# A change to a kernel

A Trainium2 kernel in Tile. Each change is traced through the code before it is run; then its result is given, and at the end why.

## The inputs

From the reference program:

~~~python
D_MODEL = 1024
BATCH = 1
SEQ = 1024
DEPTH = 2
DEC_BATCH = 8
DEC_SEQ = 8
PAST_LEN = 2048
PAGE_SIZE = 128
N_A_LAYERS = DEPTH // 2
D_MIX = D_MODEL
D_MEM = D_MODEL // 4
D_MAIN = D_MIX - D_MEM
MEM_HEADS = 4
MEM_HEAD_DIM = D_MEM // MEM_HEADS
MEM_TOKENS = 256
S5_GROUP_CH = 16
S5_GROUPS = D_MAIN // S5_GROUP_CH
S5_STATE = 64
S5_CHUNK = 128
FOX_HEAD_DIM = 64
FOX_HEADS = D_MAIN // FOX_HEAD_DIM
Q_BLOCK = 128
D_FF = 4 * D_MODEL
RMS_EPS = 1e-6
NEG_INF = -1e30
kernel_name = "yoco_s5_fox_hybrid_step"
~~~

## The kernel

This version passes the check below. Parts that the changes do not touch are left out, as marked.

~~~python
import math
from contextlib import ExitStack, nullcontext
import concourse.bass as bass
import concourse.tile as tile
from concourse import mybir
from concourse._compat import with_exitstack
F32 = mybir.dt.float32
F32R = mybir.dt.float32r
I32 = mybir.dt.int32
AF = mybir.ActivationFunctionType
ALU = mybir.AluOpType
AX = mybir.AxisListType
PSUM = bass.MemoryType.PSUM
# ... lines 14 to 16 left out
NC = len(CH)
CN = 272
# ... lines 19 to 38 left out
def yoco_step(ctx: ExitStack, tc: tile.TileContext, I, O, upto=99, dbg=None):
    nc = tc.nc
    V, S, G, PE, SY = nc.vector, nc.scalar, nc.gpsimd, nc.tensor, nc.sync
# ... lines 42 to 54 left out
    class Place:
        def __init__(self, area, lo, hi):
            self.t, self.o, self.hi = area, lo, hi
        def words(self, n):
            self.o += n
            assert self.o <= self.hi, (self.o, self.hi)
            return Place(self.t, self.o - n, self.o)
        def sub(self, o, n):
            assert self.o + o + n <= self.hi
            return Place(self.t, self.o + o, self.o + o + n)
        def at(self, shape, dt=F32):
            n = math.prod(shape[1:])
            assert self.o + n <= self.hi, (shape, self.o, self.hi)
            return shaped(self.t.tile[0:shape[0], self.o:self.o + n], shape, dt)
        def __call__(self, shape, dt=F32):
            return self.words(math.prod(shape[1:])).at(shape, dt)
        def ring(self, n, size):
            return Ring([self.words(size) for _ in range(n)])
    class Ring:
        def __init__(self, places):
            self.p, self.i = places, 0
        def __call__(self, shape, dt=F32):
            self.i += 1
            return self.p[(self.i - 1) % len(self.p)].at(shape, dt)
# ... lines 79 to 113 left out
        SY.dma_start(out=t, in_=I[name])
# ... lines 115 to 123 left out
    sq0 = flex.words(3 * 768)
    sq = Ring([sq0.sub(768 * i, 768) for i in range(3)])
    rs0 = flex.words(3 * 384)
    rsr = Ring([rs0.sub(384 * i, 384) for i in range(3)])
    nt0 = flex.words(4 * 432)
    nt = Ring([nt0.sub(432 * i, 432) for i in range(4)])
# ... lines 130 to 151 left out
    def mm(out, a, b, first, last):
        PE.matmul(out, a, b, start=first, stop=last)
# ... lines 154 to 204 left out
        V.tensor_tensor(t, rs, rs, op=ALU.mult)
        V.scalar_tensor_tensor(t, ps[:, :w], EPS, t, op0=ALU.add, op1=ALU.mult)
        V.tensor_scalar(t, t, -0.5, 1.5, op0=ALU.mult, op1=ALU.add)
        V.tensor_tensor(rs, rs, t, op=ALU.mult)
# ... lines 209 to 223 left out
        V.tensor_scalar(t, t, MAGIC, None, op0=ALU.subtract)
        V.scalar_tensor_tensor(x, t, -LN2_H, x, op0=ALU.mult, op1=ALU.add)
        V.scalar_tensor_tensor(x, t, -LN2_L, x, op0=ALU.mult, op1=ALU.add)
        V.tensor_scalar(ni, t, 127.0, None, op0=ALU.add)
        V.tensor_scalar(ni, ni, 23, None, op0=ALU.logical_shift_left)
# ... lines 229 to 231 left out
        V.scalar_tensor_tensor(out, out, 1.0, ni.bitcast(F32), op0=ALU.add, op1=ALU.mult)
    def after(ins):
        return tc.issue_after(ins.ins) if ins else nullcontext()
# ... lines 235 to 243 left out
    def out_proj(ys, w, hs, done, ins=None):
        Pq[:] = phase_mlp()
        more = [Pq[i].sub(WT * j, WT).at([128, 8, 128], F32R) for i in (2, 3) for j in range(2)]
# ... lines 247 to 279 left out
    def operands(b11, b12, b21, b22, extra, put, which=(0, 1, 2, 5, 6)):
# ... lines 281 to 298 left out
    def weight_ops(src, cells, sh, more=False):
# ... lines 300 to 303 left out
        SY.dma_start(out=raw, in_=src[0])
# ... lines 305 to 312 left out
        at = turn["at"]
        r = [wr[j].at([128, 2, *sh], F32R) for j in at]
# ... lines 315 to 318 left out
        if more:
            r.append(wr[turn["free"]].at([128, 2, *sh], F32R))
            put(7, a21)
        G.tensor_tensor(a22, a21, a22, op=ALU.add)
        G.tensor_tensor(a21, a11, a21, op=ALU.subtract)
        G.tensor_tensor(a11, a22, a11, op=ALU.subtract)
# ... lines 325 to 327 left out
        G.tensor_tensor(a12, a12, a11, op=ALU.subtract)
# ... lines 329 to 331 left out
    def seven(lhs, rhs, nk, gs, tmp, out):
        s1, u2, u4 = (t[:, gs] for t in tmp)
        def product(i):
            n = turn["bank"] = (turn["bank"] + 1) % 3
            v = shaped(banks[:, 1024 * n:1024 * n + 1024], [128, 2, 512], F32)[:, :, 0:CN]
            for g in range(gs.start, gs.stop):
                for k in range(nk):
                    mm3(v[:, g], *lhs(i, k), *rhs(i, g, k), k == 0, k == nk - 1)
            return v[:, gs]
        S.activation(s1, product(0), AF.Copy)
        yield
        V.tensor_tensor(u2, product(1), s1, op=ALU.add)
# ... lines 344 to 346 left out
        V.tensor_tensor(u4, product(3), u2, op=ALU.add)
# ... lines 348 to 350 left out
        V.tensor_tensor(u2, p, u2, op=ALU.add)
# ... lines 352 to 356 left out
    def by_turns(*seqs):
        for _ in zip(*seqs):
            tick()
    def mlp_norm(h, c, gi):
        w = CH[c][1]
        last = c == NC - 1
        s1 = rms_sums(h, w)
        SY.dma_start(out=hmid[c], in_=h)
        x = h
        def rest():
            rs = rms_scale(s1, w)
            if last:
# ... lines 369 to 371 left out
            else:
                V.tensor_tensor(x, h, rs[:, None, :].broadcast_to([128, 8, w]), op=ALU.mult)
# ... lines 374 to 381 left out
            if last:
# ... lines 383 to 389 left out
            elif not last:
                operands(*b, nt0.at([128, 4, w]), put, (1, 5))
                held.append(lambda: operands(*b, None, put, (6,)))
            else:
# ... lines 394 to 396 left out
                held.append(lambda: operands(*b, setA[0].at([128, 4, w]), put, (1, 6)))
        defer(2, rest)
    def mlp(l, hs, done, each=None):
        sh = [128, 2, CN]
        tmps = Ring([setA[i].sub(544 * j, 544) for i, j in
                     ((3, 0), (2, 0), (1, 1), (3, 1), (2, 1), (1, 2), (1, 3), (3, 2), (3, 3), (1, 0))])
        first = Ring([setA[i].sub(544 * j, 544) for i, j in
                      ((0, 0), (0, 1), (0, 2), (0, 3), (1, 2), (1, 3), (1, 0))])
        hl = Ring([setA[i].sub(1088 * j, 1088) for i, j in ((2, 1), (0, 0), (0, 1))])
        hl4 = [hl.p[i] for i in (0, 1, 2, 0)]
        late = []
        def up_weights(j, more=False):
# ... lines 409 to 411 left out
        hring = Ring(hplace)
        residual = setC[0]
        loads = []
        def load_on(to, src):
            with after(loads[-1]) if loads else nullcontext():
                loads.append(SY.dma_start(out=to, in_=src))
        def to_hidden(j, q):
# ... lines 419 to 423 left out
            if b < 7:
                operands(q[0][0], q[0][1], q[1][0], q[1][1], tmps(sh), put)
                return
            for (m, n), place in zip(((0, 0), (1, 1), (0, 1), (1, 0)), hl4):
# ... lines 428 to 432 left out
                if late:
                    load_operands(late.pop(0))
# ... lines 435 to 438 left out
        def next_operands(b):
            t = [hring([128, 2, 2, 2 * CN], F32R) for _ in range(7)]
# ... lines 441 to 447 left out
        for n, j in enumerate(jorder):
            take = tmps if n else first
            tmp = [take(sh) for _ in range(3)]
            q = [[take(sh) for _ in range(2)] for _ in range(2)]
            for gs in (slice(0, 1), slice(1, 2)) if n < 2 else (slice(0, 2),):
                if n == 0 and gs.start:
                    continue
                def out(m, n, ps, u):
                    x = q[m][n][:, gs]
# ... lines 457 to 459 left out
                by_turns(seven(lambda i, k: (W[i][:, 0, k, :], W[i][:, 1, k, :]),
                               lambda i, g, k: (xop(i, g)[:, 0, k, :], xop(i, g)[:, 1, k, :]), 4, gs, tmp, out))
# ... lines 462 to 476 left out
            else:
# ... lines 478 to 480 left out
                late[:] = [(4, 5, 6)]
                hl4 = [hl.p[1], hl.p[0], hl.p[2], setA[1].sub(1088, 1088)]
# ... lines 483 to 485 left out
        small = joined([sq0, rs0])
        tmps = Ring([small.sub(544 * i, 544) for i in range(6)])
        for b in range(7):
# ... lines 489 to 494 left out
            for d in range(2):
                if b + d:
                    W = down_weights(b, d)
                def down(e):
# ... lines 499 to 505 left out
                    return seven(lambda i, k: (W[i][:, 0, e, k, :], W[i][:, 1, e, k, :]),
                                 lambda i, g, k: tuple(ops[i][:, k, x, CN * g:CN * g + CN] for x in range(2)),
                                 2, slice(0, 2), [tmps(sh) for _ in range(3)], out)
# ... lines 509 to 511 left out
                for e in range(2):
                    m0 = 4 * d + 2 * e
                    by_turns(down(e))
                    if 0 < b < 5:
                        for m in range(m0, m0 + 2):
                            hc = hs[b - 1][:, m, :]
                            G.tensor_tensor(hc, hc, hr[:, m, :], op=ALU.add)
        ebank = Banks([0, 1, 2, 3, 4, 5, 6])
        hc = []
        for k in range(4):
            t = Pq[k].at([128, 2, T], F32R)
            SY.dma_start(out=t.bitcast(F32), in_=hcnv[k])
            hc.append(t)
        W = [wall(I["w_down"][l, 7, i], [128, 4, 256]) for i in range(4)]
        for c, (t0, w) in enumerate(CH):
            for m in range(8):
                H, L = W[m // 2]
                ms = slice(128 * (m % 2), 128 * (m % 2) + 128)
                ps = ebank([128, 512])
                for k in range(4):
                    x = hc[k][:, :, t0:t0 + w]
                    mm3(ps[:, :w], H[:, k, ms], L[:, k, ms], x[:, 0, :], x[:, 1, :], k == 0, k == 3)
                r = hs[c][:, m, :]
# ... lines 535 to 537 left out
            done(hs[c], c)
# ... lines 539 to 544 left out
    hscr = [dt_(f"hscr{c}", [128, 8, w]) for c, (_, w) in enumerate(CH)]
# ... lines 546 to 555 left out
    def make_ev_qmem(l, first, ring):
        def ev(i, c, ps, w):
            t = ring([128, w])
            S.activation(t, ps, AF.Copy, scale=0.125)
            SY.dma_start(out=qmscr[l][:, i - first, CH[c][0]:CH[c][0] + w], in_=t)
        return ev
    def mem_attn(l, pf, pr, mb, oring, ys_to=None, extra=None):
        kb0, qr0, qf0, pw0 = pr.words(2048), pr.words(1024), pf.words(512), pf.words(3072)
        kb = [kb0.sub(1024 * i, 1024).at([128, 2, 512], F32R) for i in range(2)]
        qr = Ring([qr0.sub(256 * i, 256) for i in range(4)])
        qfr = Ring([qf0.sub(256 * i, 256) for i in range(2)])
        prr = Ring([pw0.sub(1024 * i, 1024) for i in range(2)])
        kt, vt = (pw0.sub(2048 + 512 * i, 512).at([128, 2, 256]) for i in range(2))
        SY.dma_start(out=kt, in_=mkscr[l])
        SY.dma_start(out=vt, in_=mvscr[l])
        G.memset(kb0.at([128, 2048], F32R).bitcast(F32), 0.0)
        for e in range(2):
            es = slice(64 * e, 64 * e + 64)
            cs = slice(256 * e, 256 * e + 256)
            split(kb[0][es, :, cs], kb[1][es, :, cs], kt[es])
        if extra:
            kvr = [extra.words(512) for _ in range(8)]
            sp, qs, qb = (x.at(d) for x, d in ((pw0.sub(2048, 512), [128, 2, 2, 128]), (kvr[7], [128, 2, 64]),
                                              (pf.words(512), [128, 8, 2, 32])))
        else:
            kvr = [pw0.sub(512 * i, 512) for i in (0, 1, 2, 3, 5)]
            ys, qb = pf([128, 2, 64]), pw0.sub(2048, 512).at([128, 8, 2, 32])
            sp, qs = qf0.at([128, 2, 2, 128]), qr0.at([128, 2, 64], F32R).bitcast(F32)
        kvr = Ring(kvr)
        so = sp.rearrange("p b m k -> p (b m k)")[:, 0:256]
        def samples():
            SY.dma_start(out=qs, in_=qmscr[l][:, :, 1024:1088])
            G.memset(qb, 0.0)
            for a in range(2):
                for e in range(2):
                    es = slice(64 * e, 64 * e + 64)
                    h = 2 * a + e
                    G.tensor_copy(qb[es, :, a, 8 * h:8 * h + 8],
                                  qs[es, a, :].rearrange("p (s n) -> p n s", s=8))
# ... lines 595 to 602 left out
            for g in range(2):
                ps = mb([128, 256])
                for a in range(2):
                    for n in range(4):
                        mm(ps[32 * n:32 * n + 32, :], qb[:, 4 * g + n, a, :], kc[4 * g + n][:, a, :], a == 0, a == 1)
                load_next(4)
                st = stats([128, 12])
                V.tensor_reduce(st[:, 0:1], ps, axis=AX.X, op=ALU.max, negate=True)
# ... lines 611 to 619 left out
                for n in range(4):
                    for m in range(2):
                        mm(po[32 * n:32 * n + 32, :], sp[:, 1, m, 32 * n:32 * n + 32], vc[4 * g + n][:, m, :],
# ... lines 623 to 628 left out
                for a in range(2):
                    for e in range(2):
                        es = slice(64 * e, 64 * e + 64)
                        src = tp[es, a, :, 2 * a + e, :]
                        to = [x.rearrange("p (s n) -> p n s", s=8)[:, 4 * g:4 * g + 4, :] for x in (
                            [x[es, 6 + a, SAM] for x in ys_to] if ys_to else [ys[es, a, :]])]
# ... lines 635 to 642 left out
        for b in range(8):
            qf = qfr([128, 2, 128])
            SY.dma_start(out=qf, in_=qmscr[l][:, :, 128 * b:128 * b + 128])
            qh = [qr([128, 2, 128], F32R) for _ in range(2)]
            split(qh[0], qh[1], qf)
            o = oring([128, 2, 128])
            for a in range(2):
# ... lines 650 to 653 left out
                V.tensor_reduce(st[:, 0:2], ps, axis=AX.X, op=ALU.max, negate=True)
                pw = prr([128, 2, 4, 128])
                p = pw[:, 0].rearrange("p (e t) m -> p e (t m)", e=2)
# ... lines 657 to 662 left out
                for i in range(4):
                    PE.transpose(tp[:, i, :], pw[:, 0, i, :], ident)
                if a:
                    S.activation(pw[:, 1], tp, AF.Copy)
                else:
                    V.tensor_copy(pw[:, 1], tp)
                po = mb([128, 128])
                for m in range(2):
                    for e in range(2):
                        h = 2 * a + e
                        mm(po[64 * e:64 * e + 64, :], vt[:, m, 64 * h:64 * h + 64], pw[:, 1, 2 * e + m, :],
                           m == 0, m == 1)
                S.activation(o[:, a, :], po, AF.Copy)
                if a:
                    SY.dma_start(out=ymscr[l][:, :, 128 * b:128 * b + 128], in_=o)
                if extra and b > 1:
                    next(sm, None)
                yield
        for _ in sm:
            yield
    def load_ym(l, c, w=None):
        xH, xL = pair(c)
        t0, w = CH[c][0], w or CH[c][1]
        t = sq([128, 2, w])
        SY.dma_start(out=t, in_=ymscr[l][:, :, t0:t0 + w])
        split(xH[:, 6:8, 0:w], xL[:, 6:8, 0:w], t)
    ones_m = top([128, 128])
    V.memset(ones_m, 1.0 / 1024.0)
    epst, hpi, one1 = top([128, 1]), top([128, 1]), top([128, 1])
    V.memset(epst, EPS)
    V.memset(hpi, math.pi / 2)
# ... lines 694 to 702 stand in the diff
    prm, tg, jg = pp([128, 72]), pp([128, 9]), pp([128, 24])
    SY.dma_start(out=prm, in_=I["s5_alog"])
    gains = const("gains", [128, 6, 8])
    dmas = []
    def halves(srcs, Hs, Ls, shape=(128, 4, 256), raws=wf[2:4]):
        r = []
        for kh in range(2):
            raw, H, L = raws[kh].at(shape), Hs[kh].at(shape, F32R), Ls[kh].at(shape, F32R)
            dmas.append(SY.dma_start(out=raw, in_=srcs[kh]))
            split(H, L, raw, G if kh else V)
            r.append((H, L))
        return r
    def mem_load(Hs, Ls):
        return zip(*halves([I["memT"][:, 4 * kh:4 * kh + 4, :] for kh in range(2)], Hs, Ls))
    mH, mL = mem_load(wr[4:6], wr[6:8])
    SY.dma_start(out=tg, in_=I["tgrid"])
    SY.dma_start(out=jg, in_=I["jgrid"])
    ident = const("ident", [128, 128])
    causal = const("causal", [128, 128])
    def mem_keys(l, e):
        return [wtwo(I["w_mk"][l, m], [128, 8, 128], e) for m in range(2)]
    def mem_keys_of(l, kvring, wk):
        kt = kvring([128, 2, 256])
        for m in range(2):
# ... lines 727 to 731 left out
            S.activation(kt[:, m, :], ps[:, :256], AF.Copy)
        SY.dma_start(out=O["mkT"][l], in_=kt)
        SY.dma_start(out=mkscr[l], in_=kt)
    def mem_values_of(l, kvring, wv):
        vt = kvring([128, 2, 256])
        for mt in range(2):
            ps = dbank([128, 512])
            sl = slice(128 * mt, 128 * mt + 128)
            for k in range(8):
                a, b = k // 4, k % 4
                mm3(ps[:, :256], mH[a][:, b, sl], mL[a][:, b, sl],
                    wv[a][0][:, b, :], wv[a][1][:, b, :], k == 0, k == 7)
            S.activation(vt[:, mt, :], ps[:, :256], AF.Copy)
        SY.dma_start(out=O["mv"][l], in_=vt)
        SY.dma_start(out=mvscr[l], in_=vt)
# ... lines 747 to 752 left out
    wide = Ring([nt0.sub(768 * i, 768) for i in range(2)])
    def norm0(c):
        w = CH[c][1]
        ps = nbank([128, 512])
        for i in range(4):
            t = wide([128, 2, w])
            S.activation(t, hx[c][:, 2 * i:2 * i + 2, :], AF.Square)
            for j in range(2):
                mm(ps[:, :w], ones_m, t[:, j, :], i + j == 0, i + j == 4)
# ... lines 762 to 765 left out
    wk1 = halves([I["w_mk"][1, m] for m in range(2)],
                 *([x.sub(1024 * i, 1024) for i in range(2)] for x in rest_), [128, 8, 128], wf[0:2])
    after_x = dmas[-1]
    wv = halves([I["w_mv"][0, kh] for kh in range(2)],
                *([x.sub(3072, 1024), x.sub(4096, 1024)] for x in rest_))
    hx += [load_x(c, after_x) for c in range(1, NC)]
    kvr = Ring([u3.sub(0, 512), u3.sub(512, 512)])
    norm0(0)
    mem_keys_of(0, kvr, wk)
    wv1 = halves([I["w_mv"][1, kh] for kh in range(2)], [rest_[0].sub(2048, 1024), wr[2]],
                 [rest_[1].sub(2048, 1024), wr[3]])
# ... lines 777 to 783 left out
    def trig(e, sin_o, cos_o, grid, wh, wl, ph, t):
        e.tensor_tensor(ph, grid, wh, op=ALU.mult)
        V.tensor_scalar(t, ph, MAGIC, MAGIC, op0=ALU.add, op1=ALU.subtract)
        e.tensor_tensor(ph, ph, t, op=ALU.subtract)
        e.tensor_tensor(t, grid, wl, op=ALU.mult)
        e.tensor_tensor(ph, ph, t, op=ALU.add)
        V.tensor_scalar(t, ph, MAGIC, MAGIC, op0=ALU.add, op1=ALU.subtract)
        e.tensor_tensor(ph, ph, t, op=ALU.subtract)
        V.tensor_scalar(ph, ph, 0.49999997, -0.49999997, op0=ALU.min, op1=ALU.max)
        S.activation(sin_o, ph, AF.Sin, scale=TWO_PI)
        V.scalar_tensor_tensor(t, ph, -1.0, ph, op0=ALU.mult, op1=ALU.max)
        S.activation(cos_o, t, AF.Sin, scale=-TWO_PI, bias=hpi)
    cmask = pp([128, 16])
    SY.dma_start(out=cmask, in_=I["cmask"])
    s5d = pp([128, 6])
    SY.dma_start(out=s5d, in_=I["s5_d"])
# ... lines 800 to 802 left out
    V.tensor_tensor(x1, ar, dt, op=ALU.mult)
    V.tensor_tensor(th, ai, dt, op=ALU.mult)
    V.tensor_scalar(t1, th, 1.0 / TWO_PI, MAGIC, op0=ALU.mult, op1=ALU.add)
    V.tensor_scalar(t1, t1, MAGIC, None, op0=ALU.subtract)
# ... lines 807 to 811 left out
    V.tensor_tensor(t1, th, rhf, op=ALU.subtract)
    wh, wl = tiny(), tiny()
    V.tensor_scalar(t2, rhf, IT_L, None, op0=ALU.mult)
    V.scalar_tensor_tensor(t2, t1, 1.0 / TWO_PI, t2, op0=ALU.mult, op1=ALU.add)
    V.tensor_scalar(t1, rhf, IT_H, None, op0=ALU.mult)
    V.tensor_tensor(wh, t1, t2, op=ALU.add)
    V.tensor_scalar(wh, wh, 24.0, 24.0, op0=ALU.add, op1=ALU.subtract)
    V.tensor_tensor(wl, t1, wh, op=ALU.subtract)
    V.tensor_tensor(wl, wl, t2, op=ALU.add)
    wh8, wl8 = tiny(), tiny()
    V.tensor_scalar(t1, wh, 8.0, None, op0=ALU.mult)
    V.tensor_scalar(t2, t1, MAGIC, MAGIC, op0=ALU.add, op1=ALU.subtract)
    V.tensor_tensor(wh8, t1, t2, op=ALU.subtract)
    V.tensor_scalar(wl8, wl, 8.0, None, op0=ALU.mult)
    sh = [128, 9, 24]
    tgb = tg[:, :, None].broadcast_to(sh)
    def rowb(a):
        return a[:, None, :].broadcast_to(sh)
    are, aim, mag = pp(sh), pp(sh), pp(sh)
    tmp = early([128, 2, 9, 24])
    q1, q2 = tmp[:, 0], tmp[:, 1]
    V.tensor_tensor(q1, tgb, rowb(x1), op=ALU.mult)
    expacc(mag, q1, q2, early([128, 9, 24], I32))
# ... lines 835 to 849 stand in the diff
    trig(V, ts_, tc_, jg[:, None, :].broadcast_to(sh3), wh8[:, :, None].broadcast_to(sh3),
         wl8[:, :, None].broadcast_to(sh3), t3[:, 0], t3[:, 1])
    cr, ci, den = pp([128, 24]), pp([128, 24]), tiny()
    V.tensor_tensor(den, ar, ar, op=ALU.mult)
    V.tensor_tensor(t1, ai, ai, op=ALU.mult)
    V.tensor_tensor(den, den, t1, op=ALU.add)
    V.reciprocal(den, den)
    V.tensor_scalar(t1, are[:, 7, :], 1.0, None, op0=ALU.subtract)
    V.tensor_tensor(cr, t1, ar, op=ALU.mult)
    V.tensor_tensor(t2, aim[:, 7, :], ai, op=ALU.mult)
    V.tensor_tensor(cr, cr, t2, op=ALU.add)
    V.tensor_tensor(cr, cr, den, op=ALU.mult)
    V.tensor_tensor(ci, aim[:, 7, :], ar, op=ALU.mult)
# ... lines 863 to 905 stand in the diff
        def pw(a):
# ... lines 907 to 917 stand in the diff
            for i in range(4):
# ... lines 919 to 946 stand in the diff
        SY.dma_start(out=kscr[q], in_=kp.rearrange("p t c -> p (t c)"))
        M = mring([128, 8, 128], F32R).bitcast(F32)
# ... lines 949 to 969 stand in the diff
            z = zr([128, 8, 34])
            n = 34 if c < NC - 1 else 26
            S.activation(z[:, :, 0:n].rearrange("p s j -> p j s"),
                         ps[:, 0:8 * n].rearrange("p (j s) -> p j s", s=8), AF.Copy)
            if c == NC - 1:
                S.activation(z[:, :, 26:34], ps[:, SAM].rearrange("p (s n) -> p s n", s=8), AF.Copy)
            S.dma_start(out=zscr[q].rearrange("s p j -> p s j")[:, :, 34 * c:34 * c + 34], in_=z)
        dense([I["w_in0"][q0 + i] for i in range(n)], xn, ev_z, wtwo)
        r = []
        for q in range(q0, q0 + n):
            U = uring[q % 3]
            U = U.at([128, 8, 136]) if q % 3 else U.at([128, 8, 136], F32R).bitcast(F32)
            SY.dma_start(out=U, in_=zscr[q].rearrange("s (c g) j -> (s c) g j", g=8))
            r.append(U)
        return r
# ... lines 985 to 991 stand in the diff
            for r in range(2):
                for h in range(2):
                    mm(ps[64 * h:64 * h + 64, r, 136 * pr:136 * pr + 136],
                       P[:, pr, r, 64 * h:64 * h + 64], U[:, 4 * hh + 2 * pr + h, :], True, True)
# ... lines 996 to 1003 stand in the diff
        V.tensor_tensor(B[:, :, :, 0:127], dd, Es[:, None, :, 1:128].broadcast_to(s4), op=ALU.mult)
        G.memset(X[:, :, :, 0:1], 0.0)
        V.tensor_tensor(X[:, 0, :, 1:128], A[:, 0, :, 0:127], B[:, 1, :, 0:127], op=ALU.add)
        V.tensor_tensor(X[:, 1, :, 1:128], A[:, 1, :, 0:127], B[:, 0, :, 0:127], op=ALU.subtract)
        for a in range(2):
            m8 = mag[:, 0, 2 * u + a:2 * u + a + 1].broadcast_to([128, 128])
            for r in range(2):
# ... lines 1011 to 1051 stand in the diff
                us.extend(s5_in(q + 3))
            yield
    left = units()
    for _ in range(QM):
        next(left)
    dense([I["w_in0"][6], I["w_in0"][7]], xn, make_ev_qmem(0, 0, zr), wtwo, each=lambda: next(left, None))
    for _ in left:
        pass
    f1, f2 = nt([128, 2, 24, 9]), nt([128, 2, 24, 9])
    s9 = [128, 2, 24, 9]
    V.tensor_tensor(f1, h9, are[:, 0, :][:, None, :, None].broadcast_to(s9), op=ALU.mult)
    V.tensor_tensor(f2, h9, aim[:, 0, :][:, None, :, None].broadcast_to(s9), op=ALU.mult)
    V.tensor_tensor(d9, d9, f1, op=ALU.add)
    V.tensor_tensor(d9[:, 0], d9[:, 0], f2[:, 1], op=ALU.subtract)
    V.tensor_tensor(d9[:, 1], d9[:, 1], f2[:, 0], op=ALU.add)
    SY.dma_start(out=O["s5f"], in_=d9)
    if upto == 2:
        return
    SY.dma_start(out=bgl, in_=I["b_glu"])
    V.tensor_scalar(bgl, bgl, 0.5, None, op0=ALU.mult)
    pf, pr = phase("glu", 4096, 2048 + 1024 + 1536)
    ga = joined(setA)
    zring = ga.sub(0, 2176).ring(2, 1088)
    extra = ga.words(4096)
    raws = ga.words(6 * 768)
    gring = Ring([raws.sub(384 * i, 384) for i in range(12)])
    wr_ = joined(wr)
    gwp = [wr_.sub(768 * i, 768) for i in range(10)] + [pr.words(768) for _ in range(2)]
    yx = [pair(c) for c in range(NC)]
    gw, gi = [], None
    for i in range(6):
        raw = raws.sub(768 * i, 768).at([128, 6, 128])
        SY.dma_start(out=raw, in_=I["w_glu"][i])
# ... lines 1085 to 1087 left out
        gw.append((H, L))
    for q in range(6):
        zs = zring([128, 8, 136])
        zi = SY.dma_start(out=zs, in_=yscr[q].rearrange("(t c) g j -> (c g) t j", c=16))
        for c in range(NC):
            sl = [x[:, q, :].rearrange("p (t j) -> p t j", t=8) for x in yx[c]]
            split(sl[0], sl[1], zs[:, :, 34 * c:34 * c + 34])
    with after(zi):
        SY.dma_start(out=pidx, in_=I["page_rows"])
        SY.dma_start(out=hrow, in_=I["head_rows"])
# ... lines 1098 to 1104 left out
    def past_sums():
        for i in range(2):
            V.tensor_tensor_scan(fp[i], one1[0:96, :].broadcast_to([96, 1024]), fp[i],
                                 0.0 if i == 0 else fp[0][:, 1023:1024], op0=ALU.mult, op1=ALU.add)
        V.tensor_copy(fe, fp[1][:, 1023:1024])
        for i in range(2):
            V.tensor_scalar(fp[i], fp[i], fe[:, 0:1], None, op0=ALU.subtract)
            SY.dma_start(out=fpast[:, 1024 * i:1024 * i + 1024], in_=fp[i])
    mem = mem_attn(0, pf, pr, Banks([2, 3, 4, 5, 6]), rsr, yx[NC - 1], extra)
    for c, (t0, w) in enumerate(CH):
        if c == 2:
            with after(gi):
                past_rows()
        if c == 3:
            with after(vi):
# ... lines 1120 to 1122 left out
        for m in range(6):
# ... lines 1124 to 1127 left out
            t = nt([128, w])
            y = gring([128, w])
            S.activation(t, ps[:, :w], AF.Tanh, scale=0.5, bias=bgl[:, m:m + 1])
            V.tensor_tensor(y, xH[:, m, :].bitcast(F32), xL[:, m, :].bitcast(F32), op=ALU.add)
            vi = V.scalar_tensor_tensor(y, t, 1.0, y, op0=ALU.add, op1=ALU.mult)
            held.append(y)
# ... lines 1134 to 1143 left out
    hs = [load_x(c, zi) for c in range(NC)]
    for c in range(NC):
        load_ym(0, c, 208 if c == NC - 1 else None)
    out_proj(yx, I["w_out"][0], hs, lambda h, c: mlp_norm(h, c, 2), zi)
# ... lines 1148 to 1152 left out
    sums = [sq.p[2].sub(384 * (c % 2), 384) for c in range(NC)]
    two = Ring(sq.p[0:2])
    def add_square(r, c, m):
# ... lines 1156 to 1159 left out
        else:
            t = nt([128, w])
            S.activation(t, r, AF.Square)
            V.tensor_tensor(a, a, t, op=ALU.add)
    def summed(c):
        w = CH[c][1]
        ps = nbank([128, 512])
        mm(ps[:, :w], ones_m, sums[c].at([128, w]), True, True)
        return ps
    def mlp0_done(h, c):
        SY.dma_start(out=hscr[c], in_=h)
        ps = summed(c)
        def rest():
            w = CH[c][1]
            rs = rms_finish(ps, w, nt([128, w]))
            for i in range(4):
                t, k = two([128, 2, w]), slice(2 * i, 2 * i + 2)
                V.tensor_tensor(t, h[:, k, :], rs[:, None, :].broadcast_to([128, 2, w]), op=ALU.mult)
                split(xn[c][0][:, k, :], xn[c][1][:, k, :], t, (V, G)[i % 2])
        defer(4, rest)
    mlp(0, hs, mlp0_done, add_square)
# ... lines 1181 to 1183 left out
    ev_qm = make_ev_qmem(1, 0, nt)
    def ev_q1(i, c, ps, w):
        t = nt([128, w])
        S.activation(t, ps, AF.Copy, scale=0.125)
        n = min(w, 1024 - CH[c][0])
        SY.dma_start(out=qtscr[i0 + i][:, CH[c][0]:CH[c][0] + n], in_=t[:, 0:n])
# ... lines 1190 to 1195 left out
    flo, fhi = fa.words(3712), fa
    mem = mem_attn(1, Place(flo.t, flo.o, flo.hi), fr.sub(0, 3072), Banks([2, 3, 4, 5, 6]), sq)
# ... lines 1198 to 1204 left out
    for _ in mem:
        pass
    ptr, vring, oring = flo.ring(2, 192), flo.ring(3, 768), flo.ring(1, 256)
    vsr, ver = fr.ring(2, 1024), fr.ring(2, 512)
    sk = joined(setA)
    sring = sk.ring(2, 2048)
    kring = sk.ring(3, 1536)
    qbp = [p.words(768) for p in (fhi, flo)]
# ... lines 1213 to 1216 left out
    vring.p.append(fhi.words(768))
    qs = vring.p[3].at([128, 6, 64])
    for a in range(6):
        SY.dma_start(out=qs[:, a, :], in_=qsscr[a])
    SY.dma_start(out=ptab, in_=I["page_table"].rearrange("(o b) p -> o (b p)", o=1))
    for i in range(2):
        t = qb[i]
        G.memset(t, 0.0)
        for a in range(6):
            for e in range(2):
                es = slice(64 * e, 64 * e + 64)
                o = 8 * ((2 * a + e) % 4)
                G.tensor_copy(t[es, :, a, o:o + 8],
                              qs[es, a, :].rearrange("p (s n) -> p n s", s=8)[:, 4 * i:4 * i + 4, :])
    nphys = I["cache_kT"].shape[0]
    pages = []
    def page(b, j, dst, src):
        with tc.issue_after(pages[-6].ins) if len(pages) >= 6 else nullcontext():
            r = SY.value_load(ptab[0:1, 16 * b + j:16 * b + j + 1], min_val=0, max_val=nphys - 1)
        pages.append(SY.dma_start(out=dst, in_=src[bass.ds(r, 1)].rearrange("o p f -> p (o f)")))
    sbank, obank = Banks([2]), Banks([4])
    def samples_past():
        scs = {}
        def keys(b, u):
# ... lines 1241 to 1248 left out
            for i in range(2):
                for t in range(3):
                    mm(ps[32 * t:32 * t + 32], qb[b // 4][:, b % 4, 2 * t + i, :], kt[:, :, 2 * t + i, :],
                       i == 0, i == 1)
            cs = scs[b][:, 256 * u:256 * u + 256]
            V.tensor_tensor_reduce(cs, ps.rearrange("p a k -> p (a k)"), cs, 1.0, -3.0e38,
                                   ALU.subtract, ALU.max, pmax[:, b, u:u + 1])
        def weights(b):
            V.tensor_reduce(mneg[:, b:b + 1], pmax[:, b, :], axis=AX.X, op=ALU.max, negate=True)
# ... lines 1258 to 1263 left out
        for b in range(8):
            po = obank([96, 256])
            for u in range(8):
# ... lines 1267 to 1270 left out
                pt = ptr([128, 2, 96])
                if u % 2:
                    S.activation(pt, tp[:, :, 0:96], AF.Copy)
                else:
                    V.tensor_copy(pt, tp[:, :, 0:96])
                for j in range(2):
                    vt = vring([128, 768])
                    page(b, 2 * u + j, vt, I["cache_v"])
                    for t in range(3):
                        mm(po[32 * t:32 * t + 32], pt[:, j, 32 * t:32 * t + 32], vt[:, 256 * t:256 * t + 256],
# ... lines 1281 to 1297 left out
    SY.dma_start(out=bfb, in_=I["b_f"])
    for j in range(3):
        W = [wall(I["w_vf"][j, kh], [128, 4, 260], gain=gains[:, 4, 4 * kh:4 * kh + 4]) for kh in range(2)]
        for b in range(9):
            t0 = 128 * b if b < 8 else 960
            ls_ = slice(t0, t0 + 128)
# ... lines 1304 to 1308 left out
            t = nt([128, 256])
            S.activation(t, ps[:, 0:256], AF.Copy)
            V.tensor_copy(lg[:, b, 4 * j:4 * j + 4], ps[:, 256:260])
            cs = slice(256 * j, 256 * j + 256)
# ... lines 1313 to 1323 left out
    V.tensor_tensor(lg, lg, bfb[:, None, :].broadcast_to([128, 9, 12]), op=ALU.add)
    ltt = sq0.at([128, 5, 9, 12])
# ... lines 1326 to 1328 left out
    V.tensor_scalar(lt[2], lt[1], 2.0, None, op0=ALU.add)
    V.reciprocal(lt[2], lt[2])
    V.tensor_tensor(lt[0], lt[1], lt[2], op=ALU.mult)
    V.tensor_tensor(lt[1], lt[0], lt[0], op=ALU.mult)
# ... lines 1333 to 1335 left out
    V.scalar_tensor_tensor(lt[2], lt[2], 1.0, lt[0], op0=ALU.add, op1=ALU.mult)
    V.tensor_scalar(lg, lg, 0.0, None, op0=ALU.min)
    V.scalar_tensor_tensor(lg, lt[2], -2.0, lg, op0=ALU.mult, op1=ALU.add)
    SY.dma_start(out=O["logf"], in_=lg)
    F, FH, NF = (sq0.sub(o, 1024).at([12, 1024], d) for o, d in ((0, F32), (1024, F32R), (1024, F32)))
    tbank = Banks([5, 6, 7])
    for i in range(2):
# ... lines 1343 to 1345 left out
        V.tensor_tensor_scan(F[:, 512 * i:512 * i + 512], one1[0:12, :].broadcast_to([12, 512]),
# ... lines 1347 to 1349 left out
    S.activation(FH, F, AF.Copy)
    V.tensor_tensor(FL, F, FH.bitcast(F32), op=ALU.subtract)
    SY.dma_start(out=fscr[0], in_=NF)
    SY.dma_start(out=fscr[1], in_=F)
    S.activation(NF, NF, AF.Copy, scale=-1.0)
    S.activation(F, F, AF.Copy, scale=-1.0)
    SY.dma_start(out=fscr[2], in_=NF)
    SY.dma_start(out=fscr[3], in_=F)
# ... lines 1358 to 1362 left out
    SY.dma_start(out=cscr, in_=cn.rearrange("p s n -> p (s n)"))
    def ev_k(i, c, ps, w):
        t = nt([128, w])
        S.activation(t, ps, AF.Copy)
        t0 = CH[c][0]
        SY.dma_start(out=O["kT"][:, i, t0:t0 + w], in_=t)
        SY.dma_start(out=ktscr[i][:, t0:t0 + w], in_=t)
    for i in range(6):
        dense([I["w_k"][i]], xn, lambda _, c, ps, w, i=i: ev_k(i, c, ps, w), gained(4), each=lambda: step(RATE[1]))
    hlr = [Ring([x[c].sub(6 * CH[c][1], 512) for c in range(NC)]) for x in (setB, setC)]
    wfl = joined(wf[2:4])
    xring = Ring(wf[0:2])
    pring = Ring([sq0.sub(0, 1024), sq0.sub(1024, 1024), rs0, wfl.words(1024), wfl.words(1024)])
    yr = Ring([nt0.sub(256 * i, 256) for i in range(6)])
# ... lines 1377 to 1379 left out
    for e in range(2):
        a_ = [wr[4 * e + i].at([128, 1024], F32R) for i in range(4)]
        r1, r2 = 64 - 64 * e, 96 - 64 * e
        os_ = slice(64 - 64 * e, 128 - 64 * e)
# ... lines 1384 to 1387 left out
        aug.append((a_, r1, r2))
    def fox_head(a, e, tq, tk):
        t, r1, r2 = aug[e]
        h = 2 * a + e
        es = slice(64 * e, 64 * e + 64)
        for hf in range(2):
            cs = slice(512 * hf, 512 * hf + 512)
            split(t[0][es, cs], t[1][es, cs], tq[es, cs], G)
            split(t[2][es, cs], t[3][es, cs], tk[es, cs], G)
        for i, (d, r) in enumerate(((t[0], r2), (t[1], r2), (t[2], r1), (t[3], r1))):
            SY.dma_start(out=d[r:r + 1, :].bitcast(F32), in_=fscr[i, h:h + 1, :])
    def fox_rows(a, e, b):
        t = aug[e][0]
        L = 128 * b + 128
        qs_ = slice(128 * b, L)
# ... lines 1403 to 1408 left out
        for i, k0 in enumerate(range(0, L, cut)):
# ... lines 1410 to 1415 left out
            V.tensor_reduce(st[:, i:i + 1], ps[:, :n], axis=AX.X, op=ALU.max, negate=True)
            parts.append((ps, k0, n))
# ... lines 1418 to 1427 left out
    def fox_values(a, e, j, p, vs):
        es, os_ = (slice(64 * i, 64 * i + 64) for i in (e, 1 - e))
        for c in range(j + 1):
            tb = tfbank([128, 2, 256])
            for k in range(2):
                for i in range(2):
                    PE.transpose(tb[:, k, 128 * i:128 * i + 128], p[i][:, 2 * c + k, :], ident)
            H, L = (r([128, 2, 256], F32R) for r in hlr)
            split(H, L, tb)
            if c == 0:
                o = ofs([128, 256])
            for k in range(2):
                mm(o, vs[:, 2 * c + k, :], H[:, k, :], c + k == 0, False)
                mm(o, vs[:, 2 * c + k, :], L[:, k, :], False, c == j and k == 1)
            yield
        t, y = yr([128, 256]), yr([128, 256])
        S.activation(t[es], o[os_], AF.Copy)
        V.tensor_tensor(y[es], o[es], t[es], op=ALU.add)
# ... lines 1446 to 1451 left out
    def fox_load(a):
        tq, tk = xring([128, 1024]), xring([128, 1024])
        SY.dma_start(out=tq, in_=qtscr[a])
        SY.dma_start(out=tk, in_=ktscr[a][:, 0:1024])
# ... lines 1456 to 1458 left out
        SY.dma_start(out=v.bitcast(F32), in_=vsplit[:, :, h, :])
# ... lines 1460 to 1482 left out
        for _ in vals:
# ... lines 1484 to 1486 left out
    for _ in past:
# ... lines 1488 to 1495 left out
        SY.dma_start(out=kn[:, a, :], in_=ktscr[a][:, 960:1088])
    SY.dma_start(out=vn, in_=vscr)
    SY.dma_start(out=cb, in_=bass.AP(tensor=cscr.tensor, offset=cscr.offset, ap=[[64, 12], [0, 8], [1, 64]]))
    SY.dma_start(out=cq, in_=cscr.rearrange("h (s n) -> (h s) n", s=8))
    SY.dma_start(out=smk, in_=I["smask"])
# ... lines 1501 to 1524 left out
    for g in range(2):
# ... lines 1526 to 1530 left out
        pt = ptn([128, 4, 96])
# ... lines 1532 to 1540 left out
        for i in range(2):
# ... lines 1542 to 1544 left out
            for e in range(2):
                es = slice(64 * e, 64 * e + 64)
# ... lines 1547 to 1551 left out
    hs = []
    for c in range(NC):
        h = chunk(setA, c)
        SY.dma_start(out=h, in_=hscr[c])
# ... lines 1556 to 1582 left out
def _layout(x):
# ... lines 1584 to 1587 left out
    def st(w):
        K, M = w.shape
# ... lines 1590 to 1592 left out
    def mv(w, nw):
        K, M = w.shape
        return c(w.reshape(K // 512, 4, 128, M // nw, nw).transpose(3, 0, 2, 1, 4))
    A = {}
    X = np.concatenate([f["x_prompt"][0], f["x_sample"].transpose(1, 0, 2).reshape(64, 1024)], 0)
# ... lines 1598 to 1630 left out
    pr = lambda a: a.reshape(24, 2, 64, *a.shape[2:]).transpose(1, 2, 0, *range(3, a.ndim + 1)).reshape(128, 24, *a.shape[2:])
# ... lines 1632 to 1641 left out
    h0 = np.stack([f["state_s5_re"][0], f["state_s5_im"][0]])
# ... lines 1643 to 1655 left out
    I = {k: nc.dram_tensor("in_" + k, v.shape, mybir.dt.from_np(v.dtype), kind="ExternalInput").ap()
         for k, v in arrays.items()}
# ... lines 1658 to 1677 left out
~~~

## The check

Each version is built for the chip and then run in the instruction-level simulator with its race detector on. The run must end, and the outputs must be finite and agree with the reference within bounds. A version can fail by a data race, a semaphore race, a deadlock, NaN or inf, wrong values, a read of memory that it has not written, or a refusal by the build. The simulator fills memory that was never written with NaN and refuses most reads of bytes that still belong to an earlier tile. Tile gives a tile its slot at its first write; tiles of one tag take their slots in the order in which the code first writes them, while other ready work may be reordered; a deadlock over slots is found when the kernel is built.

## Change 1, to the kernel above

~~~diff
--- before.py
+++ after.py
@@ -694,9 +694,10 @@
     V.memset(one1, 1.0)
     pp, _ = phase("prep", P_WORDS)
     late = joined(setA)
-    Pr, Er = late.ring(3, 1024), late.ring(3, 512)
-    abr, xring = late.ring(2, 1024), late.ring(2, 512)
+    Pr, Er = late.ring(3, 1024), Ring([late.words(1024), sq0.sub(0, 1024)])
+    abr, xring = late.ring(2, 1088), late.ring(2, 512)
     qring = Ring(wf[2:4] + [late.words(1024)])
+    etr = [nt0.sub(1200, 512)]
     u3 = pp.words(1088)
     scr = pp.words(2560)
     early = scr.sub(0, 2560)
@@ -835,15 +836,10 @@
     trig(V, aim, are, tgb, rowb(wh), rowb(wl), q1, q2)
     V.tensor_tensor(are, are, mag, op=ALU.mult)
     V.tensor_tensor(aim, aim, mag, op=ALU.mult)
-    W1, W2 = pp([128, 8, 48]), pp([128, 8, 48])
+    Wr, Wi = pp([128, 24, 8]), pp([128, 24, 8])
     for t in range(8):
-        for h in range(2):
-            hs = slice(64 * h, 64 * h + 64)
-            r, i = are[hs, 7 - t, :], aim[hs, 7 - t, :]
-            S.activation(W1[0:64, t, h::2], r, AF.Copy)
-            S.activation(W1[64:128, t, h::2], i, AF.Copy, scale=-1.0)
-            G.tensor_copy(W2[0:64, t, h::2], i)
-            G.tensor_copy(W2[64:128, t, h::2], r)
+        S.activation(Wr[:, :, t], are[:, 7 - t, :], AF.Copy)
+        S.activation(Wi[:, :, t], aim[:, 7 - t, :], AF.Copy)
     tc_, ts_ = pp([128, 24, 24]), pp([128, 24, 24])
     t3 = early([128, 2, 24, 24])
     sh3 = [128, 24, 24]
@@ -863,43 +859,41 @@
     V.tensor_tensor(t2, t1, ai, op=ALU.mult)
     V.tensor_tensor(ci, ci, t2, op=ALU.subtract)
     V.tensor_tensor(ci, ci, den, op=ALU.mult)
-    bd = pp([128, 4, 2, 32])
+    bb = pp([128, 6, 2, 4, 16])
+    bc = u3.at([128, 6, 2, 4, 16])
+    SY.dma_start(out=bc, in_=I["s5_b"].rearrange("q p r a c -> p q r a c"))
+    tb = rs0.at([128, 6, 4, 16])
+    crb, cib = (x.rearrange("p (q a) -> p q a", a=4)[:, :, :, None].broadcast_to([128, 6, 4, 16]) for x in (cr, ci))
+    V.tensor_tensor(bb[:, :, 0], crb, bc[:, :, 0], op=ALU.mult)
+    V.tensor_tensor(tb, cib, bc[:, :, 1], op=ALU.mult)
+    V.tensor_tensor(bb[:, :, 0], bb[:, :, 0], tb, op=ALU.subtract)
+    V.tensor_tensor(bb[:, :, 1], crb, bc[:, :, 1], op=ALU.mult)
+    V.tensor_tensor(tb, cib, bc[:, :, 0], op=ALU.mult)
+    V.tensor_tensor(bb[:, :, 1], bb[:, :, 1], tb, op=ALU.add)
+    bd = pp([128, 2, 4, 32])
     G.memset(bd, 0.0)
     kp = pp([128, 15, 16])
     G.memset(kp, 0.0)
-    bcr, ccr, c0r = pp.ring(2, 128), pp.ring(2, 256), pp.ring(1, 128)
-    bbr, tbr, tar = Ring([sq0.sub(2176, 128)]), Ring([rs0.sub(1088, 64)]), scr.ring(1, 512)
-    ptr, tqr, etr = scr.ring(1, 1024), scr.ring(1, 512), scr.ring(1, 512)
+    ccr = pp.ring(2, 128)
+    tar, ptr, tqr = scr.ring(1, 512), scr.ring(1, 1024), scr.ring(1, 512)
+    etr.append(scr.words(512))
     h9, d9 = pp([128, 2, 24, 9]), pp([128, 2, 24, 9])
-    h0 = nt.p[3].at([128, 48, 8])
-    zr = Ring(nt.p[0:3])
+    hsm = nt0.sub(816, 384).at([128, 2, 24, 8])
+    zr = Ring([nt0.sub(272 * i, 272) for i in range(3)])
     wl_ = joined(wr[4:8])
     mring = wl_.ring(3, 1024)
     uring = [wl_, rs0, u3]
-    sgr = Ring([sq0.sub(544 * i, 544) for i in range(2)])
     yr = Ring([sq0.sub(1088 + 544 * i, 544) for i in range(2)])
     mbank, sbank, ybank = Banks([6, 7]), Banks([2]), Banks([4, 5])
     def prep(q):
         p0 = 4 * q
         prs = slice(p0, p0 + 4)
-        bc = bcr([128, 2, 4, 16])
-        SY.dma_start(out=bc, in_=I["s5_b"][q])
-        cc = ccr([128, 2, 8, 16])
-        SY.dma_start(out=cc, in_=I["s5_c"][q])
-        bb = bbr([128, 2, 4, 16])
-        tb = tbr([128, 4, 16])
-        crb = cr[:, prs, None].broadcast_to([128, 4, 16])
-        cib = ci[:, prs, None].broadcast_to([128, 4, 16])
-        V.tensor_tensor(bb[:, 0], crb, bc[:, 0], op=ALU.mult)
-        V.tensor_tensor(tb, cib, bc[:, 1], op=ALU.mult)
-        V.tensor_tensor(bb[:, 0], bb[:, 0], tb, op=ALU.subtract)
-        V.tensor_tensor(bb[:, 1], crb, bc[:, 1], op=ALU.mult)
-        V.tensor_tensor(tb, cib, bc[:, 0], op=ALU.mult)
-        V.tensor_tensor(bb[:, 1], bb[:, 1], tb, op=ALU.add)
+        cc = ccr([128, 2, 4, 16])
         for h in range(2):
             hs = slice(64 * h, 64 * h + 64)
-            for r in range(2):
-                S.activation(bd[64 * r:64 * r + 64, :, h, 16 * h:16 * h + 16], bb[hs, r], AF.Copy)
+            SY.dma_start(out=cc[hs], in_=I["s5_c"][q][hs].rearrange("p r (a h) c -> p h r a c", h=2)[:, h])
+            S.activation(bd[hs, :, :, 16 * h:16 * h + 16], bb[hs, q], AF.Copy)
+        S.activation(cc[:, 1], cc[:, 1], AF.Copy, scale=-1.0)
         P = Pr([128, 2, 512])
         pt = ptr([128, 4, 2, 8, 16])
         ta = tar([128, 4, 8, 16])
@@ -907,11 +901,11 @@
             return a[:, 1:9, prs].rearrange("p s a -> p a s")[:, :, :, None].broadcast_to([128, 4, 8, 16])
         def mt(a):
             return a[:, :, None, :].broadcast_to([128, 4, 8, 16])
-        V.tensor_tensor(pt[:, :, 0], pw(are), mt(bb[:, 0]), op=ALU.mult)
-        V.tensor_tensor(ta, pw(aim), mt(bb[:, 1]), op=ALU.mult)
+        V.tensor_tensor(pt[:, :, 0], pw(are), mt(bb[:, q, 0]), op=ALU.mult)
+        V.tensor_tensor(ta, pw(aim), mt(bb[:, q, 1]), op=ALU.mult)
         V.tensor_tensor(pt[:, :, 0], pt[:, :, 0], ta, op=ALU.subtract)
-        V.tensor_tensor(pt[:, :, 1], pw(are), mt(bb[:, 1]), op=ALU.mult)
-        V.tensor_tensor(ta, pw(aim), mt(bb[:, 0]), op=ALU.mult)
+        V.tensor_tensor(pt[:, :, 1], pw(are), mt(bb[:, q, 1]), op=ALU.mult)
+        V.tensor_tensor(ta, pw(aim), mt(bb[:, q, 0]), op=ALU.mult)
         V.tensor_tensor(pt[:, :, 1], pt[:, :, 1], ta, op=ALU.add)
         for u in range(2):
             ps = mbank([128, 4, 128])
@@ -919,28 +913,24 @@
                 PE.transpose(ps[:, i, :],
                              pt[:, 2 * u + i // 2, i % 2].rearrange("p s c -> p (s c)"), ident)
             S.activation(P[:, u], ps.rearrange("p a b -> p (a b)"), AF.Copy)
-        Q = qring([128, 8, 8, 16])
-        c0 = c0r([128, 8, 16])
+        Q = qring([128, 2, 4, 8, 16])
         def wt(a):
-            return a[:, :, 8 * q:8 * q + 8].rearrange("p t g -> p g t")[:, :, :, None].broadcast_to([128, 8, 8, 16])
+            return a[:, prs, :, None].broadcast_to([128, 4, 8, 16])
         def ct(i):
-            return cc[:, i][:, :, None, :].broadcast_to([128, 8, 8, 16])
-        G.tensor_tensor(Q, wt(W1), ct(0), op=ALU.mult)
+            return cc[:, i][:, :, None, :].broadcast_to([128, 4, 8, 16])
         for i in range(2):
-            gs = slice(4 * i, 4 * i + 4)
+            G.tensor_tensor(Q[:, i], wt(Wr), ct(i), op=ALU.mult)
             tq = tqr([128, 4, 8, 16])
-            G.tensor_tensor(tq, wt(W2)[:, gs], ct(1)[:, gs], op=ALU.mult)
-            G.tensor_tensor(Q[:, gs], Q[:, gs], tq, op=ALU.subtract)
-        S.activation(c0[0:64], cc[0:64, 0], AF.Copy)
-        S.activation(c0[64:128], cc[64:128, 1], AF.Copy, scale=-1.0)
+            G.tensor_tensor(tq, wt(Wi), ct(1 - i), op=ALU.mult)
+            G.tensor_tensor(Q[:, i], Q[:, i], tq, op=ALU.subtract if i else ALU.add)
+        Q = Q.rearrange("p r a t c -> p r a (t c)")
         ps = mbank([128, 128])
         for pr in range(4):
             o = ps[32 * pr:32 * pr + 32]
-            for h in range(2):
-                mm(o[:, 0:16], bd[:, pr, h, :], c0[:, 2 * pr + h, :], h == 0, h == 1)
-            for h in range(2):
-                mm(o[:, 16:128], bd[:, pr, h, :],
-                   Q[:, 2 * pr + h, 0:7, :].rearrange("p t c -> p (t c)"), h == 0, h == 1)
+            for r in range(2):
+                mm(o[:, 0:16], bd[:, r, pr, :], cc[:, r, pr, :], r == 0, r == 1)
+            for r in range(2):
+                mm(o[:, 16:128], bd[:, r, pr, :], Q[:, r, pr, 0:112], r == 0, r == 1)
         S.activation(kp[:, 7:15, :].rearrange("p t c -> p (t c)"), ps, AF.Copy)
         V.scalar_tensor_tensor(kp[:, 7, :], cmask, s5d[:, q:q + 1], kp[:, 7, :],
                                op0=ALU.mult, op1=ALU.add)
@@ -949,21 +939,21 @@
         kv = kscr[q].rearrange("(g c) x -> c g x", c=16)
         for s in range(8):
             SY.dma_start(out=M[16 * s:16 * s + 16], in_=kv[:, :, 112 - 16 * s:240 - 16 * s])
-        return P, M, Q.rearrange("p g t c -> p g (t c)")
-    def phases_of(u):
-        E = Er([128, 2, 2, 8, 16])
-        t = etr([128, 2, 2, 8, 16])
-        us = slice(2 * u, 2 * u + 2)
-        sh = [128, 2, 8, 16]
+        return P, M, Q
+    def phases_of(q):
+        E = Er([128, 2, 4, 8, 16])
+        sh = [128, 4, 8, 16]
+        t = [x.at(sh) for x in etr]
+        us = slice(4 * q, 4 * q + 4)
         (cl, ch), (sl, sh_) = ((x[:, us, None, 0:16].broadcast_to(sh), x[:, us, 16:24, None].broadcast_to(sh))
                                for x in (tc_, ts_))
         V.tensor_tensor(E[:, 0], ch, cl, op=ALU.mult)
-        V.tensor_tensor(t[:, 0], sh_, sl, op=ALU.mult)
-        V.tensor_tensor(E[:, 0], E[:, 0], t[:, 0], op=ALU.subtract)
+        V.tensor_tensor(t[0], sh_, sl, op=ALU.mult)
+        V.tensor_tensor(E[:, 0], E[:, 0], t[0], op=ALU.subtract)
         G.tensor_tensor(E[:, 1], sh_, cl, op=ALU.mult)
-        G.tensor_tensor(t[:, 1], ch, sl, op=ALU.mult)
-        G.tensor_tensor(E[:, 1], E[:, 1], t[:, 1], op=ALU.add)
-        return [x.rearrange("p a x y -> p a (x y)") for x in (E[:, 0], E[:, 1])]
+        G.tensor_tensor(t[1], ch, sl, op=ALU.mult)
+        G.tensor_tensor(E[:, 1], E[:, 1], t[1], op=ALU.add)
+        return E.rearrange("p e a x y -> p e a (x y)")
     def s5_in(q0, n=1):
         def ev_z(i, c, ps, w):
             q = q0 + i
@@ -985,7 +975,7 @@
     def s5_unit(q, hh, U, P, M, Q, E):
         u = 2 * q + hh
         P = P[:, hh].rearrange("p (a r x) -> p a r x", a=2, r=2)
-        Ec, Es = E
+        Ec, Es = (E[:, i, 2 * hh:2 * hh + 2] for i in range(2))
         o = 512 * 2
         ps = shaped(banks[:, o:o + 1024], [128, 2, 512], F32)
         for pr in range(2):
@@ -996,8 +986,8 @@
         d = ps[:, :, 0:272].rearrange("p r (a j) -> p r a j", a=2)
         S.activation(d9[:, :, 2 * u:2 * u + 2, :], d[:, :, :, 127:136], AF.Copy)
         s4 = [128, 2, 2, 127]
-        ab = abr([128, 2, 2, 2, 128])
-        A, B = ab[:, 0], ab[:, 1]
+        ab = abr([128, 2, 2, 2, 136])
+        As, A, B = ab[:, 0], ab[:, 0, :, :, 0:128], ab[:, 1, :, :, 0:128]
         X = xring([128, 2, 2, 128])
         dd = d[:, :, :, 0:127]
         V.tensor_tensor(A[:, :, :, 0:127], dd, Ec[:, None, :, 1:128].broadcast_to(s4), op=ALU.mult)
@@ -1011,41 +1001,40 @@
                 V.tensor_tensor_scan(X[:, r, a], m8, X[:, r, a], 0.0, op0=ALU.mult, op1=ALU.add)
         s5b = [128, 2, 2, 128]
         G.tensor_tensor(A, X, Ec[:, None].broadcast_to(s5b), op=ALU.mult)
-        V.tensor_tensor(B, X, Es[:, None].broadcast_to(s5b), op=ALU.mult)
-        Sg = sgr([128, 4, 136])
-        Sv = Sg.rearrange("p (a h) j -> p h a j", h=2)
+        V.tensor_tensor(B[:, 0], X[:, 0], Es, op=ALU.mult)
+        V.scalar_tensor_tensor(B[:, 1], X[:, 1], -1.0, Es, op0=ALU.mult, op1=ALU.mult)
+        hc = slice(2 * u, 2 * u + 2)
+        G.tensor_tensor(h9[:, 0, hc, 0:1], A[:, 0, :, 127:128], B[:, 1, :, 127:128], op=ALU.add)
+        G.tensor_tensor(h9[:, 1, hc, 0:1], A[:, 1, :, 127:128], B[:, 0, :, 127:128], op=ALU.add)
+        S.activation(As[:, :, :, 128:136], hsm[:, :, 2 * u:2 * u + 2, :], AF.Copy)
+        Y = yr([128, 4, 136])
+        o = [ybank([128, 2, 136]) for _ in range(2)]
+        for i in range(2):
+            for h in range(2):
+                g = 4 * hh + 2 * i + h
+                mm(o[h][:, i], M[:, g, :], U[:, g, :], True, False)
+            for r, x, n, last in ((0, B[:, 1], 128, False), (1, B[:, 0], 128, False),
+                                  (0, As[:, 0], 136, False), (1, As[:, 1], 136, True)):
+                for h in range(2):
+                    hs = slice(64 * h, 64 * h + 64)
+                    mm(o[h][:, i, 0:n], Q[hs, r, 2 * hh + i], x[hs, i], False, last)
         for h in range(2):
-            hs = slice(64 * h, 64 * h + 64)
-            V.tensor_tensor(Sv[0:64, h, :, 0:128], A[hs, 0], B[hs, 1], op=ALU.subtract)
-            G.tensor_tensor(Sv[64:128, h, :, 0:128], A[hs, 1], B[hs, 0], op=ALU.add)
-        hc = slice(2 * u, 2 * u + 2)
-        G.tensor_tensor(h9[:, 0, hc, 0:1], A[:, 0, :, 127:128], B[:, 1, :, 127:128], op=ALU.subtract)
-        G.tensor_tensor(h9[:, 1, hc, 0:1], A[:, 1, :, 127:128], B[:, 0, :, 127:128], op=ALU.add)
-        S.activation(Sg[:, :, 128:136], h0[:, 4 * u:4 * u + 4, :], AF.Copy)
-        Y = yr([128, 4, 136])
-        for i in range(2):
-            ps2 = ybank([128, 272])
-            for g in (2 * i, 2 * i + 1):
-                o = ps2[:, 136 * (g % 2):136 * (g % 2) + 136]
-                mm(o, M[:, 4 * hh + g, :], U[:, 4 * hh + g, :], True, False)
-                mm(o, Q[:, 4 * hh + g, :], Sg[:, g, :], False, True)
-            S.activation(Y[:, 2 * i:2 * i + 2, :].rearrange("p b j -> p (b j)"), ps2, AF.Gelu_apprx_tanh)
+            S.activation(Y[:, h::2, :], o[h], AF.Gelu_apprx_tanh)
         S.dma_start(out=yscr[q][:, 4 * hh:4 * hh + 4, :], in_=Y)
-    SY.dma_start(out=h0, in_=I["s5_h0g"])
+    SY.dma_start(out=hsm, in_=I["s5_h0p"])
     tabs = [prep(0)]
     us = s5_in(0, 2)
-    es = [phases_of(0), phases_of(1)]
+    es = [phases_of(0)]
     tabs.append(prep(1))
     us += s5_in(2)
     def units():
         for u in range(12):
             q, hh = u // 2, u % 2
             if u == 2:
-                with after(dmas[-1]):
-                    SY.dma_start(out=h9[:, :, :, 1:9], in_=I["s5_h0p"])
-            s5_unit(q, hh, us[q], *tabs[q], es[u])
-            if u < 10:
-                es.append(phases_of(u + 2))
+                S.activation(h9[:, :, :, 1:9], hsm, AF.Copy)
+            s5_unit(q, hh, us[q], *tabs[q], es[q])
+            if hh == 0 and q < 5:
+                es.append(phases_of(q + 1))
             if hh == 0 and q < 4:
                 tabs.append(prep(q + 2))
             if hh and q < 3:
~~~

### Trace

1. Hunks in order.
- `Er` becomes two 1024-word places (`late`, `sq0[0:1024]`), `abr` grows to 1088, and `etr` starts at `nt0.sub(1200, 512)`.
- `W1/W2` become `Wr/Wi` [128,24,8].
- `bb` is computed once for all q; `bc` sits in `u3`, `tb` in `rs0`; `bd` is [128,2,4,32]; `hsm` and `zr` are in `nt0`; `sgr` is removed.
- `prep`: `cc` is loaded per half and `cc[:,1]` is negated.
- The `pt` operands are indexed by q.
- `Q` is [128,2,4,8,16]; the kernel matmuls sum over r.
- `phases_of` works per q.
- `Ec, Es` are slices.
- `ab` rows become 136 wide.
- The output matmuls use 64-partition operands into `o[0]`, `o[1]`; `h9` is filled from `hsm`; `es` is indexed by q.

2. Space. `late` before: 3072+1536+2048+1024+1024 = 8704 words. After: 3072+1024+2176+1024+1024 = 8320, so it shrinks. `pp`: `W` 768→384, `bb` +768, `bd` stays 256, rings 256+512+128=896→256. The net is −256. `scr`: 512+1024+512+512 = 2560, equal to its size. `nt0` (1728 words): `zr` 0..816, `hsm` 816..1200, `etr[0]` 1200..1712, all disjoint; z needs 8·34 = 272. `sq0`: E takes 0..1024 and `yr` takes 1088..2176. All the asserts hold.

3. Borrowed places. `bc` takes `u3[0:768]`, also used by `kvr` and later by `uring[2]`. `tb` takes `rs0[0:384]`, later `uring[1]`. Both are consumed at once into `bb`, before `s5_in` writes U in program order. These are slices of an area tile, ordered by its access history. Whether a `kvr` or `rsr` value, or deferred norm work, is live across these lines depends on lines 777–783 and the `defer` helper, which are left out. `hsm` overlaps `wide[1]` (768..1536); the printed `norm0(0)` comes earlier. `make_ev_qmem(0, 0, zr)` uses the narrowed `zr` with [128,w], w ≤ 272, which fits exactly. `f1, f2 = nt(...)` overwrite `hsm` only after all units.

4. Who writes before reads. `cc[hs]` for h=0,1 fills all partitions. The source slice `[:, h]` is [64,2,4,16] with a contiguous 16-element last dimension. `bd` is memset, then its diagonal blocks are written. `A[...,0:128]` is written by the GpSimd product, `As[...,128:136]` by the copy from `hsm`, and `B` 0:128 by two vector ops. B's columns 128:136 are never read, since `B[:,1][hs,i]` is 128 wide. `hsm` is loaded before `prep(0)`. `h9[...,1:9]` is written at u=2 and read at the end. No unwritten read appears.

5. Layout of `s5_c`. The old code paired `cc[0:64,0]` and `−cc[64:128,1]` with state rows re/im, and W1, W2 used both `ct(0)` and `ct(1)` on all partitions. So both halves hold the same C per group g = 2a+h. The new slice takes group 2a+h on half h, matching `are`'s layout (pair a, partition 64h+state). For `s5_h0p`, it was DMAed into `h9[:,:,:,1:9]`, shape [128,2,24,8], the same as `hsm`.

6. Algebra. After negation cc0=Cr and cc1=−Ci. Q0 = Wr·Cr + Wi·(−Ci) = Re(CW). Q1 = Wr·(−Ci) − Wi·Cr = −Im(CW). The old upper half was −i·Cr − r·Ci, the same value. Kernel: Σ_r bd[r]ᵀ·cc[r] = Br·Cr − Bi·Ci. `bd` columns 16h.. are nonzero only on half h, so output row 16h+c sees group 2pr+h only. The old layout gave the same rows.
State: S_re = A0 − X1·Es = A0 + B1 with the new sign, and S_im = A1 + B0. The loop uses r=0 with B1 and As0, and r=1 with B0 and As1. `h9` is changed to add accordingly. Group index: g = 4hh+2i+h has pair 2hh+i, half h. `Y[:, h::2]` index i is local group 2i+h. All agree with the old result.

7. Written-bits in `prep`. Group `o[:,0:16]` closes before the start of `o[:,16:128]` clears the bits of that quadrant, and data stays. Each pr has its own quadrant.

8. Written-bits in `s5_unit`. `ybank` over [4,5] gives `o[0]` and `o[1]` different banks. For i=0 each gets a start matmul over 136 columns, then four accumulations (two of 128 columns, two of 136). For i=1 the start clears the bank's bits after group 0 has closed. One group is open per bank at a time, so the sums are right.

9. Row tiles. `Q[hs,...]` and `x[hs,i]` start at partition 0 or 64 together, K=64, M=128, so the tile position matches the operands. The Trainium skill, "PSUM — Partial Sum Buffer", states that different row tiles may not write one bank at once. Can that occur here? Row tile 0 (h=0) writes only `o[0]`, and row tile 64 writes only `o[1]`. The remaining pairing is the full-array `mm(o[h][:, i], M, U, True, False)` next to a half-array matmul in the same bank. A K=128 matmul occupies every row group, so it shares rows with each half tile. The collision that the page measures concerns distinct row tiles of one tiling mode. By the Trainium skill, "TensorE: Matmul & The Clock Gate", matmuls start and end in program order, and concurrency comes from disjoint row groups. On unit u+1 the ring returns bank 4 to `o[0]` and bank 5 to `o[1]` again, provided it alternates two per unit, so h keeps its bank. The reuse also waits on the Gelu read.

10. Ring lifetimes. `Er` has two places. E0 goes in place 0. E1 is made after u=0 into place 1. E2 is made after u=2 into place 0, and E0 was last read at u=1. E5 is made after u=8 into place 1, and E3 was last read at u=7. `es[q]` exists before u=2q. `qring`/`Pr`/`mring` have three places: prep(q+2) after u=2q overwrites the tables of q−1, finished at u=2q−1. `ccr` has two places, consumed inside prep.

11. Operand legality. `scalar_tensor_tensor(B[:,1], X[:,1], -1.0, Es)`: `Es` is [128,2,128], two free dimensions, and both inputs start at partition 0. The old cross-quadrant `Sv` ops disappear. The activation into `bd[hs,:,:,16h:..]` has three free dimensions and equal partitions. The `bb` ops use [128,6,4,16] with three free dimensions. GpSimd touches no PSUM. The matmul operands are fp32 on both sides; `x[hs,i]` is a single contiguous run. `Ec[:, None]` broadcasts to three free dimensions as before. `E[:, i, 2hh:2hh+2]` picks pairs 4q+2hh.., equal to 2u...

12. Removed waits. The `after(dmas[-1])` edge only placed a DMA that no longer exists. The replacement copy reads `hsm`, whose write is tracked.

13. Weighing. Space, first writes, signs and indices all close. The riskiest new access is the half-array matmul `mm(o[h][:, i, 0:n], Q[hs, ...], x[hs, i], ...)`. It is closed by `o = [ybank([128, 2, 136]) for _ in range(2)]`, which gives each row tile its own bank. Residual risk lies in a bank check on the mixed full/half matmuls and in the unprinted users of `u3` and `rs0`. The forecast is a pass.

Verdict before the run: it passes the check (chance of passing: 66 in 100).

### Result

The version passed the check. It also gave the right result on a Trainium2 chip.

## Why change 1 passed

A near version failed with a data race:

~~~text
PsumBankConflict: PSUM bank conflict (core 0): PE WRITE(banks_63) and the earlier PE WRITE(banks_63) both use PSUM bank 4, partitions 0-31, and nothing orders them: the earlier instruction is PE instruction #625 and engine PE is only synchronized with PE instructions through #577. PSUM collision: two Tensor Engine matmuls from different row tiles (stationary operands at SBUF partitions 0 and 64, tiling mode 64x128) write the same PSUM bank quadrant (partitions 0-127 and 0-127) without ordering. The PE array runs different row tiles of one tiling mode concurrently; on trn2 this is NRT error 1004 (PSUM_COLLISION) at 4 or more fp32 columns per matmul and silently wrong sums at 1-2 columns.
[cut]
~~~

From that version to this one:

~~~diff
--- before.py
+++ after.py
@@ -1009,15 +1009,16 @@
         S.activation(As[:, :, :, 128:136], hsm[:, :, 2 * u:2 * u + 2, :], AF.Copy)
         Y = yr([128, 4, 136])
+        o = [ybank([128, 2, 136]) for _ in range(2)]
         for i in range(2):
-            ps2 = ybank([128, 272])
             for h in range(2):
-                g, hs = 4 * hh + 2 * i + h, slice(64 * h, 64 * h + 64)
-                o = ps2[:, 136 * h:136 * h + 136]
-                mm(o, M[:, g, :], U[:, g, :], True, False)
-                for r in range(2):
-                    mm(o[:, 0:128], Q[hs, r, 2 * hh + i], B[hs, 1 - r, i], False, False)
-                for r in range(2):
-                    mm(o, Q[hs, r, 2 * hh + i], As[hs, r, i], False, r == 1)
-            S.activation(Y[:, 2 * i:2 * i + 2, :].rearrange("p b j -> p (b j)"), ps2, AF.Gelu_apprx_tanh)
+                g = 4 * hh + 2 * i + h
+                mm(o[h][:, i], M[:, g, :], U[:, g, :], True, False)
+            for r, x, n, last in ((0, B[:, 1], 128, False), (1, B[:, 0], 128, False),
+                                  (0, As[:, 0], 136, False), (1, As[:, 1], 136, True)):
+                for h in range(2):
+                    hs = slice(64 * h, 64 * h + 64)
+                    mm(o[h][:, i, 0:n], Q[hs, r, 2 * hh + i], x[hs, i], False, last)
+        for h in range(2):
+            S.activation(Y[:, h::2, :], o[h], AF.Gelu_apprx_tanh)
         S.dma_start(out=yscr[q][:, 4 * hh:4 * hh + 4, :], in_=Y)
     SY.dma_start(out=hsm, in_=I["s5_h0p"])
~~~

The change replaces the 128-partition `Sg` operand with half-array matmuls: `Q[hs, r, 2 * hh + i]` and `x[hs, i]` start at partition 0 or 64, and each writes all 128 output partitions. The rule is stated by the Trainium skill, "PSUM — Partial Sum Buffer", and by the message alike: matmuls from different row tiles of one tiling mode run concurrently and may not write one bank quadrant unordered.

The near version took `ps2 = ybank([128, 272])` once per `i` and put both halves in it with `o = ps2[:, 136 * h:136 * h + 136]`. Disjoint columns do not help: h=0 and h=1 share bank 4, matching "stationary operands at SBUF partitions 0 and 64, tiling mode 64x128". Those two partitions make the pair an h=0 and an h=1 half-array matmul; the message does not show which unit they belong to. The full-array `mm(o, M[:, g, :], U[:, g, :], True, False)` between them did not count as ordering.

This version takes `o = [ybank([128, 2, 136]) for _ in range(2)]` and writes `o[h]`, so each row tile has its own bank, 272 of 512 columns. The two groups per bank run in turn, so the second start clears only a closed group's bits. The original kernel was safe with a shared bank because its matmuls there used all 128 rows.

The trace in hindsight. Step 9 decided it, and step 13 named the line that separates this version from the failing one. The pass settles that mixed full-array and half-array matmuls in one bank are accepted, and that `bc` in `u3` and `tb` in `rs0` clobber nothing live; the chip run agrees. Step 3 rested on left-out lines and said so. Step 5 inferred the `s5_c` layout from the old code. Step 9 assumed that `Banks` alternates, and step 3 that `CH` widths stay within 272; neither definition is printed.

To carry over. When a change splits a full-array matmul into 64-row operands at partitions 0 and 64, check that the row tiles of one tiling mode do not write one PSUM bank quadrant unordered, for example by giving each row tile its own PSUM bank; unordered writes to disjoint columns of one bank quadrant still collide.
